# A change to a kernel

A Trainium2 kernel in raw Bass. Each change is traced through the code before it is run; then its result is given, and at the end why.

## The inputs

From the reference program:

~~~python
D_MODEL = 1024
BATCH = 1
SEQ = 1024
DEPTH = 1
DEC_BATCH = 1
DEC_SEQ = 32
PAST_LEN = 256
CHUNK = 64
HEAD_DIM = 64
A_HEADS = D_MODEL // (2 * HEAD_DIM)
A_KV_HEADS = max(1, A_HEADS // 4)
WINDOW = 128
A_PREV_CHUNKS = -(-WINDOW // CHUNK)
A_ROWS = A_PREV_CHUNKS * CHUNK
B_HEADS = D_MODEL // (2 * HEAD_DIM)
B_PREV_CHUNKS = 8
B_ROWS = B_PREV_CHUNKS * CHUNK
REL_CLIP = 128
ROT_DIM = HEAD_DIM // 4
ROPE_THETA = 500000.0
N_GROUPS = 4
EXPERTS_PER_GROUP = 8
TOP_K = 2
EXPERT_FF = D_MODEL // 4
RMS_EPS = 1e-6
MASK_VALUE = -1e30
A_Q = A_HEADS * HEAD_DIM
A_KV = A_KV_HEADS * HEAD_DIM
B_W = B_HEADS * HEAD_DIM
IN_SPLITS = (A_Q, A_Q + A_KV, A_Q + 2 * A_KV, A_Q + 2 * A_KV + B_W, A_Q + 2 * A_KV + 2 * B_W)
IN_WIDTH = A_Q + 2 * A_KV + 3 * B_W
MIX_WIDTH = A_Q + B_W
kernel_name = 'hymba_swa_sink_chunkband_hmoe_step'
~~~

The reference program's inputs, by name, type and shape:

~~~text
x_prompt: float32 [1, 1024, 1024]
x_sample: float32 [1, 32, 1024]
cache_a_k: float32 [1, 1, 128, 2, 64]
cache_a_v: float32 [1, 1, 128, 2, 64]
cache_b_k: float32 [1, 1, 256, 8, 64]
cache_b_v: float32 [1, 1, 256, 8, 64]
norm1: float32 [1, 1024]
w_in: float32 [1, 1024, 2304]
q_norm_a: float32 [1, 64]
k_norm_a: float32 [1, 64]
q_norm_b: float32 [1, 64]
k_norm_b: float32 [1, 64]
sinks_a: float32 [1, 8]
rel_bias_b: float32 [1, 8, 257]
out_norm_a: float32 [1, 512]
out_norm_b: float32 [1, 512]
w_out: float32 [1, 1024, 1024]
norm2: float32 [1, 1024]
w_router_group: float32 [1, 1024, 4]
b_router_group: float32 [1, 4]
w_router_expert: float32 [1, 4, 1024, 8]
b_router_expert: float32 [1, 4, 8]
w_gate: float32 [1, 4, 8, 1024, 256]
w_up: float32 [1, 4, 8, 1024, 256]
w_down: float32 [1, 4, 8, 256, 1024]
~~~

## The kernel

This version passes the check below. Parts that the changes do not touch are left out, as marked.

~~~python
import numpy as np
import concourse.bass as bass
from concourse import mybir
from contextlib import ExitStack
F32 = mybir.dt.float32
BF16 = mybir.dt.bfloat16
I32 = mybir.dt.int32
ALU = mybir.AluOpType
ACT = mybir.ActivationFunctionType
AXX = mybir.AxisListType.X
D = 1024
P = 128
KD = D // P
SEQ, DEC = 1024, 32
NT = SEQ // P + 1
ROWS = NT * P
HD = 64
HEADS = 8
# ... lines 19 to 28 left out
KW = 5 * P
EW = 2 * KD * FF + 2 * D
W_PART = ((0, KD * FF), (KD * FF, 2 * KD * FF), (2 * KD * FF, EW))
FAR = 1 << 20
BIG = 1e30
CHUNK = (512, 256, 512, 512, 512)
Z_BANK = (0, 1, 2, 3, 1)
CHUNK_AT = (0, 4096, 6144, 10240, 14336)
TILE = (0, 1, 2, 3, 4, 5, 6, 8, 7)
PLACE = (0, 1, 2, 3, 4, 5, 6, 8, 7)
# ... lines 39 to 44 stand in the diff
    def enter(self, i, per):
        self.i, self.per, self.k, self.base = i, per, 0, self.base + self.k
    def leave(self, times):
        assert self.k == self.per, (self.k, self.per)
        self.base, self.k, self.i = self.base + times * self.per, 0, None
    def link(self, ins):
        ins.then_inc(self.sem, 1)
        self.k += 1
        v = self.base + self.k
        v = v if self.i is None else self.i * self.per + v
        self.eng.wait_ge(self.sem, v)
# ... lines 56 to 68 left out
def build(nc, d, o):
    ctx = ExitStack()
    with ctx:
        def sem(name):
            return ctx.enter_context(nc.semaphore(name))
# ... lines 74 to 82 left out
        ident = place(P)
        g1 = place(KD)
        norm_from = top[0]
        g64 = place(4 * HD).rearrange("p (a d) -> p a d", d=HD)
# ... lines 87 to 92 left out
        ssx, rsx = place(2), place(2)
        eps = place(1)
        ss26, rs26 = place(26), place(26)
# ... lines 96 to 108 left out
        qt = place(NT * D).rearrange("p (t g c) -> p t g c", t=NT, g=8)
# ... lines 110 to 113 left out
        KC = ROWS + CACHE_B
        ktb = place(4 * KC).rearrange("p (g c) -> p g c", g=4)
        KCA = ROWS + CACHE_A
        kta = place(KCA)
        vb = place((NT + 2) * 512).rearrange("p (t c) -> p t c", t=NT + 2)
        va = place((NT + 1) * P).rearrange("p (t c) -> p t c", t=NT + 1)
        region = top[0]
        w_in = place(KD * sum(CHUNK))
        xt = place(2 * D).rearrange("p (b k c) -> p b k c", b=2, k=KD)
# ... lines 123 to 127 left out
        bm = place(HEADS * KW).rearrange("p (h c) -> p h c", h=HEADS)
# ... lines 129 to 135 left out
        w_out = place(KD * D).rearrange("p (k c) -> p k c", k=KD)
        turned_b = place(D).rearrange("p (k c) -> p k c", k=KD)
        h2_at = top[0]
        h2 = place(2 * D).rearrange("p (b c) -> p b c", b=2)
# ... lines 140 to 142 left out
        xc = place(2 * D).rearrange("p (b c) -> p b c", b=2)
# ... lines 144 to 220 left out
        def bank(n, a=0, b=512):
            return ps[:, n * 512 + a:n * 512 + b]
# ... lines 223 to 231 left out
        s_win = [sem(f"w_in{c}_loaded") for c in range(5)]
        s_win0b = sem("w_in0_second_half_loaded")
        s_gain = sem("norm1_loaded")
        s_suma = sem("sum_matrix_loaded")
        s_xt = [sem(f"xt{j}_loaded") for j in range(2)]
        s_xr = [sem(f"xrow{j}_loaded") for j in range(2)]
# ... lines 238 to 244 stand in the diff
        s_eps = sem("eps_ready")
        s_ssq = [sem("mixer_a_head_squares_summed"), sem("mixer_b_head_squares_summed")]
        s_rsq = [sem("mixer_a_head_rstd_ready"), sem("mixer_b_head_rstd_ready")]
        s_ssx = sem("x_squares_summed")
        s_rsx = sem("x_rstd_ready")
        s_z = sem("z_chunks_made")
        s_zev = sem("z_chunks_copied")
        s_zq = [sem(f"sample_z_part{q}_made") for q in range(4)]
        s_zpc = sem("sample_z_parts_copied")
        s_zna = sem("z_normed_mixer_a")
        s_zn = sem("z_normed_mixer_b")
        s_tr = sem("z_transposed")
        s_tea = sem("transposes_copied_by_act")
        s_tev = sem("transposes_copied_by_dve")
# ... lines 259 to 264 left out
        s_pta = sem("probs_t_copied_by_act")
# ... lines 266 to 307 left out
        s_w = [[sem(f"expert{j}_{part}_loaded") for part in ("half0", "half1", "down")] for j in range(RING)]
# ... lines 309 to 342 left out
        C_TR = 5
# ... lines 344 to 357 left out
        FIRST_OUT = 15
# ... lines 359 to 389 left out
        def first_bias(t, m):
            t = TILE[t]
# ... lines 392 to 394 left out
        def pieces(do, u):
            for t in (u // 16 - 3, u // 16 - 2, u // 16 - 1):
                if 0 <= t < LAST:
# ... lines 398 to 400 left out
        def _(sp_):
            def load_x(t, j):
                sp_.dma_start(xt[:, j], d["xT"][t]).then_inc(s_xt[j], 16)
                sp_.dma_start(xr[:, j], d["x"][t]).then_inc(s_xr[j], 16)
            half = KD * CHUNK[0] // 2
            sp_.dma_start(xt[:, 0], d["xT"][0]).then_inc(s_xt[0], 16)
            sp_.dma_start(w_in[:, 0:half], d["w_in"][:, 0:half]).then_inc(s_win[0], 16)
            sp_.dma_start(xr[:, 0], d["x"][0]).then_inc(s_xr[0], 16)
            sp_.wait_ge(s_win0b, 16)
            def load_two(i):
                for j in range(2):
                    sp_.wait_ge(s_z, i * 10 + (5 * j + 1))
                    sp_.wait_ge(s_ssx, i * 10 + (5 * j + 1))
                    load_x(ORDER[i * 2 + j + 1] if isinstance(i, int) else i * 2 + (j + 1), 1 - j)
# ... lines 415 to 433 stand in the diff
            sp_.dma_start(o["vb_p"], vb[:, 4:8, :]).then_inc(s_kv, 16)
            sp_.dma_start(o["va_p"], va[:, 7, :]).then_inc(s_kv, 16)
            sp_.dma_start(o["kb_s"], ktb[:, :, SEQ:SEQ + DEC]).then_inc(s_kv, 16)
            sp_.dma_start(o["ka_s"], kta[:, SEQ:SEQ + DEC]).then_inc(s_kv, 16)
            sp_.dma_start(o["vb_s"], vb[0:DEC, 8, :]).then_inc(s_kv, 16)
            sp_.dma_start(o["va_s"], va[0:DEC, 8, :]).then_inc(s_kv, 16)
            def store_rows(t):
                sp_.wait_ge(s_x2, 2 * (t + 1))
                sp_.dma_start(o["y"][TILE[t] * P:(TILE[t] + 1) * P, :], row[:, t]).then_inc(s_x2o, 16)
                sp_.wait_ge(s_h2, t + 1)
                sp_.dma_start(h2d[TILE[t] * P:(TILE[t] + 1) * P, :], h2[:, t % 2]).then_inc(s_h2o[t % 2], 16)
            for dst, name in ((c_steps, "steps"), (c_block, "block"), (c_iota, "iota"), (c_row, "row")):
                sp_.dma_start(dst, d[name].partition_broadcast(P)).then_inc(s_rload, 16)
            for dst, name in ((c_valid, "valid"), (c_far, "far"), (c_token, "token"), (c_part, "part"), (tri, "tri"),
                              (ones, "ones")):
                sp_.dma_start(dst, d[name]).then_inc(s_rload, 16)
            def load_expert(e, parts=(0, 1, 2)):
# ... lines 451 to 455 left out
                for part in parts:
                    c0, c1 = W_PART[part]
                    for a, b in ((c0, c0 + D), (c0 + D, c1)) if e % RING == RING - 1 and part == 2 else ((c0, c1),):
                        at = weight_at(e, a)
                        sp_.dma_start(arena[:, at:at + b - a], d["wexp"][e, :, a:b]).then_inc(s_w[e % RING][part], 16)
# ... lines 461 to 468 stand in the diff
                    load_expert(0)
            sp_.wait_ge(s_ob, NU // 2)
            sp_.wait_ge(s_kv, 16 * 8)
            for e in range(1, 5):
# ... lines 473 to 496 left out
        def _(pool):
            nc.gpsimd.memset(eps, EPS).then_inc(s_eps, 1)
            pool.wait_ge(s_gain, 16)
            gain = g1.unsqueeze(2).broadcast_to([P, KD, P])
            def scale_x(wait, j):
                pool.wait_ge(s_xt[j], wait)
                nc.gpsimd.tensor_tensor(xt[:, j], xt[:, j], gain, ALU.mult).then_inc(s_xg, 1)
            scale_x(16, 0)
            with pool.Fori(0, 4) as i:
# ... lines 506 to 514 stand in the diff
            pool.wait_ge(s_tr, C_TR + 4 * NT)
            pool.wait_ge(s_ssx, 1 + 5 * NT)
            pool.wait_ge(s_z, 1 + 5 * NT)
            nc.gpsimd.memset(lt, 0.0).then_inc(s_rm, 1)
            nc.gpsimd.tensor_tensor(sum_r, ident[:, 0:NR], ident[:, HD:HD + NR], ALU.add).then_inc(s_rm, 1)
# ... lines 520 to 529 left out
            def scatter(s):
# ... lines 531 to 534 left out
                pool.indirect_dma_start(
                    out=o["y"], out_offset=bass.IndirectOffsetOnAxis(ap=slot_token[:, s:s + 1], axis=0),
                    in_=yb[:, (s + 1) % 2], in_offset=None, bounds_check=row_bound,
                    oob_is_err=False, compute_op=ALU.add).then_inc(s_add[s % 2], 16)
# ... lines 539 to 553 left out
            with pool.If(nov > 0):
# ... lines 555 to 557 left out
                with pool.Fori(0, NOVER) as i:
                    chain.enter(i, 1)
                    with pool.If(i < nov):
# ... lines 561 to 570 left out
                        pool.indirect_dma_start(
                            out=o["y"], out_offset=bass.IndirectOffsetOnAxis(ap=gidx[:, 0:1], axis=0),
                            in_=yb[:, 0], in_offset=None, bounds_check=row_bound,
                            oob_is_err=False, compute_op=ALU.add).then_inc(v_add, 16)
# ... lines 575 to 581 left out
        def _(act):
            act.sem_inc(s_zev, 5)
            act.sem_inc(s_tea, 2)
            act.sem_inc(s_ssx, 1)
            act.dma_start(g1, d["g1"]).then_inc(s_gain, 16)
            for c in range(5):
                a, n = CHUNK_AT[c], KD * CHUNK[c]
                if c == 0:
                    act.dma_start(w_in[:, n // 2:n], d["w_in"][:, n // 2:n]).then_inc(s_win0b, 16)
                else:
                    act.dma_start(w_in[:, a:a + n], d["w_in"][:, a:a + n]).then_inc(s_win[c], 16)
                if c == 2:
                    act.dma_start(ident, d["ident"]).then_inc(s_const, 16)
                    act.dma_start(g64, d["g64"].partition_broadcast(P)).then_inc(s_const, 16)
# ... lines 596 to 601 left out
            def rstd(out, ms):
                chain.link(nc.scalar.activation(out, ms, ACT.Ln, bias=eps))
                return nc.scalar.activation(out, out, ACT.Exp, scale=-0.5)
            def square_x(wait, sq1, j):
                act.wait_ge(s_xr[j], wait)
                nc.scalar.activation(xr[:, j], xr[:, j], ACT.Square, scale=D ** -0.5,
                                     accum_out=ssx[:, j:j + 1]).then_inc(s_ssx, 5)
                act.wait_ge(s_ssx, sq1)
                rstd(rsx[:, j:j + 1], ssx[:, j:j + 1]).then_inc(s_rsx, 1)
            def part_out(c):
                for q in range(4):
                    act.wait_ge(s_zq[q], c + 1)
                if c >= 2:
                    act.wait_ge(s_z, 5 * (NT - 2) + c)
                nc.scalar.activation(parts[:, c % 2, 0:CHUNK[c]], bank(5 + c % 2, 0, CHUNK[c]), ACT.Copy).then_inc(s_zpc, 1)
            def heads_rstd(m, t1):
                act.wait_ge(s_ssq[m], t1)
                h0, h1 = ((0, 10), (10, 26))[m]
                rstd(rs26[:, h0:h1], ss26[:, h0:h1]).then_inc(s_rsq[m], 1)
            def chunks_out(t5, t4, t1, tt, j):
                act.wait_ge(s_rsx, t1)
                act.wait_ge(s_tr, t4)
                vbt = vb[:, tt, :] if isinstance(tt, int) else vb[:, bass.ds(tt, 1), :].rearrange("p a c -> p (a c)")
                vat = va[:, tt, :] if isinstance(tt, int) else va[:, bass.ds(tt, 1), :].rearrange("p a c -> p (a c)")
                for c, dst in enumerate((z[:, j, 0:512], None, z[:, j, 640:1152], z[:, j, 1152:1664], vbt)):
                    if isinstance(tt, int) and tt == NT - 1:
# ... lines 628 to 633 stand in the diff
                        ins = nc.scalar.activation(vat, bank(1, 128, 256), ACT.Copy, scale=rsx[:, j:j + 1])
                    else:
                        ins = nc.scalar.activation(dst, bank(Z_BANK[c]), ACT.Copy, scale=rsx[:, j:j + 1])
# ... lines 637 to 642 stand in the diff
                nc.scalar.activation(q, bank(5).rearrange("p (g c) -> p g c", g=4), ACT.Copy,
                                     scale=HD ** -0.5).then_inc(s_tea, 1)
                act.wait_ge(s_tr, t4 + C_TR + 3)
                nc.scalar.activation(ktb[:, :, bass.ds(col, P)], bank(6).rearrange("p (g c) -> p g c", g=4),
                                     ACT.Copy).then_inc(s_tea, 1)
            square_x(16, 6, 0)
            chunks_out(0, C_TR - 4, 1, 0, 0)
# ... lines 650 to 652 left out
            act.dma_start(ktb[:, :, ROWS:], d["ckb"]).then_inc(s_cache, 16)
            act.dma_start(kta[:, ROWS:], d["cka"]).then_inc(s_cache, 16)
            act.dma_start(vb[:, NT:, :], d["cvb"]).then_inc(s_cache, 16)
            act.dma_start(va[:, NT, :], d["cva"]).then_inc(s_cache, 16)
            def two_tiles(i):
                for j in range(2):
                    square_x(i * 16 + (16 if j == 0 else 32), i * 10 + (5 * j + 11), 1 - j)
                    tile = ORDER[i * 2 + j + 1] if isinstance(i, int) else i * 2 + (j + 1)
                    turned_tile = ORDER[i * 2 + j] if isinstance(i, int) else i * 2 + j
                    chunks_out(i * 10 + 5 * (j + 1), i * 8 + (4 * j + C_TR), i * 2 + (j + 2), tile, 1 - j)
                    transposes_out(i * 8 + 4 * j, turned_tile, turned_tile * P)
            with act.Fori(0, 3) as i:
                chain.enter(i, 6)
# ... lines 666 to 672 stand in the diff
                for x in s_pv:
                    act.wait_ge(x, v + 1)
                if v >= 2:
                    act.wait_ge(s_ob, v - 1)
                nc.scalar.activation(outt[:, v % 2], pv_ps, ACT.Copy).then_inc(s_ott, 1)
            def copy_pt(u):
# ... lines 679 to 684 left out
                if not rest:
                    act.sem_inc(s_pta, 1)
# ... lines 687 to 689 left out
                c0 = 0
                full = [x for x in rest if x[2] == P]
                ins = None
                if full:
                    c0 = len(full) * P
                    ins = nc.scalar.activation(pt_of(u)[:, cut * P:cut * P + c0], bank(5, 0, c0), ACT.Copy)
# ... lines 696 to 698 left out
                ins.then_inc(s_pta, 1)
            def probs(u):
# ... lines 701 to 706 left out
                nc.scalar.activation(sp[:, u % 4, 0:width], sp[:, u % 4, 0:width], ACT.Exp, scale=-1.0,
                                     bias=shift, accum_out=psum_e[:, t % 2, c:c + 1]).then_inc(s_p, 1)
                if m == 0:
                    if t >= 1:
                        act.wait_ge(s_on, u // 2 - 7)
                    nc.scalar.activation(esink[:, h:h + 1], sinks[:, h:h + 1], ACT.Exp, bias=shift).then_inc(s_es, 1)
            def squares_out(t, parts):
# ... lines 714 to 717 left out
                for m in parts:
                    ins = nc.scalar.activation(junk[:, 512 * m:512 * m + 512], row[:, t, 512 * m:512 * m + 512], ACT.Square,
                                               scale=512 ** -0.5, accum_out=sso[:, m:m + 1])
# ... lines 721 to 723 left out
            def act_pieces(t, g):
                if t == SAMPLE and g in (11, 13):
# ... lines 726 to 728 left out
                    nc.scalar.activation(junk[:, 512 * n:512 * n + 512], bank(6), ACT.Copy).then_inc(s_ppa, 1)
                if g == when(t)["squares"]:
                    act.wait_ge(s_x2, 2 * (t + 1))
                    chain.link(nc.scalar.activation(junk, row[:, t], ACT.Square, scale=D ** -0.5, accum_out=ss2))
                    rstd(rs2, ss2).then_inc(s_s2, 1)
            def turned_out(v):
# ... lines 735 to 737 left out
                kind, t, half = turn
                made, done = ((s_t1, s_ota), (s_t2, s_h2a))[kind]
                act.wait_ge(made, 2 * t + half + 1)
                if kind == 0 and half == 0 and t >= 2:
                    for r in range(2):
                        act.wait_ge(s_r[r], t - 1)
                nc.scalar.activation(turned[t % 2][:, 4 * half:4 * half + 4], bank(5).rearrange("p (g c) -> p g c", g=4),
                                     ACT.Copy).then_inc(done, 1)
            probs(0)
            probs(1)
            for v in range(NV + 3):
# ... lines 749 to 754 stand in the diff
                pieces(act_pieces, 2 * v)
                copy_pt(2 * v - 1)
                if v % 8 == 3 and v >= 8:
                    squares_out(v // 8 - 1, (1,))
# ... lines 759 to 768 left out
            squares_out(LAST, (0, 1))
            act.wait_ge(s_t1, 2 * LAST + 1)
            for r in range(2):
                act.wait_ge(s_r[r], LAST - 1)
            nc.scalar.activation(turned[LAST % 2][:, 0:4], bank(6).rearrange("p (g c) -> p g c", g=4), ACT.Copy).then_inc(s_ota, 1)
# ... lines 774 to 776 left out
            chain.link(nc.scalar.activation(turned[SAMPLE % 2].rearrange("p k c -> p (k c)"), row[:, LAST], ACT.Square, scale=D ** -0.5,
                                            accum_out=ss2))
            rstd(rs2, ss2).then_inc(s_s2, 1)
            act.dma_start(o["y"][TILE[LAST] * P:(TILE[LAST] + 1) * P, :], row[:, LAST]).then_inc(s_x2o, 16)
            act.wait_ge(s_t2, 2 * LAST + 1)
            nc.scalar.activation(turned[LAST % 2][:, 0:4], bank(6).rearrange("p (g c) -> p g c", g=4), ACT.Copy).then_inc(s_h2a, 1)
            act.wait_ge(s_h2, NT)
            act.dma_start(h2d[TILE[LAST] * P:(TILE[LAST] + 1) * P, :], h2[:, LAST % 2]).then_inc(s_h2o[LAST % 2], 16)
# ... lines 785 to 787 left out
            def rows_t_out(s):
                act.wait_ge(s_bx, s + 1)
                nc.scalar.activation(xgt[:, s % 2, 0:4], bank(2).rearrange("p (g c) -> p g c", g=4), ACT.Copy).then_inc(s_xa, 1)
            def expert_out(s):
# ... lines 792 to 797 left out
                nc.scalar.activation(yb[:, (s + 1) % 2, 0:512], bank(5), ACT.Copy).then_inc(s_ya, 1)
            rows_t_out(0)
            for s in range(NSTEP):
# ... lines 801 to 811 left out
                nc.scalar.activation(hdt[:, s % 2], bank(4, 0, FF).rearrange("p (f c) -> p f c", f=2),
                                     ACT.Copy).then_inc(s_hta, 1)
# ... lines 814 to 817 left out
            with act.If(nov > 0):
                for j in range(2):
                    act.wait_ge(s_add[j], 16 * NSTEP // 2)
                with act.Fori(0, NOVER) as i:
                    with act.If(i < nov):
                        act.wait_ge(v_bx, i + 2)
                        nc.scalar.activation(xgt[:, 0, 0:4], bank(2).rearrange("p (g c) -> p g c", g=4), ACT.Copy).then_inc(v_xa, 1)
# ... lines 825 to 827 left out
                        nc.scalar.activation(hdt[:, 0], bank(4, 0, FF).rearrange("p (f c) -> p f c", f=2), ACT.Copy).then_inc(v_hta, 1)
                        act.wait_ge(v_y, i * 2 + 3)
                        act.wait_ge(v_done, i + 1)
                        nc.scalar.activation(yb[:, 0, 0:512], bank(5), ACT.Copy).then_inc(v_ya, 1)
                act.sem_inc(v_left, 1)
        @block.vector
        def _(dve):
            chain = Chain(dve, s_dve)
            link = chain.link
            dve.sem_inc(s_tev, 2)
            dve.wait_ge(s_const, 16 * 5)
            def norm_z(t5, tt, t1, j):
                zj = z[:, j]
                zh = zj.rearrange("p (h c) -> p h c", c=HD)
                sqh = sq.rearrange("p (h c) -> p h c", c=HD)
                def scaled(m, gains):
                    h0, h1 = ((0, 10), (10, 26))[m]
                    part = slice(h0 * HD, h1 * HD)
                    dve.wait_ge(s_zev, t5 + (2, 4)[m] + 5)
                    link(nc.vector.tensor_tensor(sq[:, part], zj[:, part], zj[:, part], ALU.mult))
                    link(nc.vector.tensor_reduce(ss26[:, h0:h1], sqh[:, h0:h1], AXX, ALU.add))
                    nc.vector.tensor_scalar(ss26[:, h0:h1], ss26[:, h0:h1], 1.0 / HD, None, ALU.mult).then_inc(s_ssq[m], 1)
                    dve.wait_ge(s_rsq[m], t1)
                    link(nc.vector.tensor_tensor(sqh[:, h0:h1], zh[:, h0:h1],
                                                 rs26[:, h0:h1].unsqueeze(2).broadcast_to([P, h1 - h0, HD]), ALU.mult))
                    for a, (i0, i1) in gains:
                        ins = nc.vector.tensor_tensor(zh[:, i0:i1], sqh[:, i0:i1],
                                                      g64[:, a:a + 1, :].broadcast_to([P, i1 - i0, HD]), ALU.mult)
                    return ins
                link(scaled(0, ((0, (0, 8)), (1, (8, 10)))))
                rp = rope[:, tt, :] if isinstance(tt, int) else rope[:, bass.ds(tt, 1), :].rearrange("p a c -> p (a c)")
                cos = rp[:, 0:8].unsqueeze(1).broadcast_to([P, 10, 8])
                sin = rp[:, 8:16].unsqueeze(1).broadcast_to([P, 10, 8])
                x1, x2 = zh[:, 0:10, 0:8], zh[:, 0:10, 8:16]
                tmp = sqh[:, 0:10]
                nc.vector.tensor_tensor(tmp[:, :, 0:8], x1, cos, ALU.mult)
                nc.vector.tensor_tensor(tmp[:, :, 8:16], x2, sin, ALU.mult)
                nc.vector.tensor_tensor(tmp[:, :, 16:24], x2, cos, ALU.mult)
# ... lines 866 to 872 stand in the diff
                dve.wait_ge(s_tr, t4 + C_TR + 4)
                q = qt[:, PLACE[tt], 4:8, :] if isinstance(tt, int) else qt[:, bass.ds(tt, 1), 4:8, :].rearrange("p a g c -> p (a g) c")
                nc.vector.tensor_scalar(q, bank(7).rearrange("p (g c) -> p g c", g=4), HD ** -0.5, None,
                                        ALU.mult).then_inc(s_tev, 1)
            norm_z(0, 0, 1, 0)
            def two_tiles(i):
                for j in range(2):
                    tile = ORDER[i * 2 + j + 1] if isinstance(i, int) else i * 2 + (j + 1)
                    turned_tile = ORDER[i * 2 + j] if isinstance(i, int) else i * 2 + j
                    norm_z(i * 10 + 5 * (j + 1), tile, i * 2 + (j + 2), 1 - j)
                    transposes_out(i * 8 + 4 * j, turned_tile, turned_tile * P)
            with dve.Fori(0, 3) as i:
                chain.enter(i, 16)
# ... lines 886 to 892 stand in the diff
                    return
                _, _, _, _, tiles, _ = unit_info(u)
                cut = (len(tiles) + 1) // 2
                dve.wait_ge(s_pt, u + 1)
# ... lines 897 to 900 left out
            def divide(v):
# ... lines 902 to 907 left out
                if m == 0:
                    dve.wait_ge(s_es, v + 2)
                    link(nc.vector.tensor_tensor(r2, s2, esink[:, h:h + 2], ALU.add))
# ... lines 911 to 915 left out
                a = 512 * m + h * HD
                nc.vector.tensor_tensor(row[:, t, a:a + P].rearrange("p (h c) -> p h c", c=HD),
                                        o_ps.rearrange("p (h c) -> p h c", c=HD),
                                        r2.unsqueeze(2).broadcast_to([P, 2, HD]), ALU.mult).then_inc(s_on, 1)
# ... lines 920 to 926 stand in the diff
                                                   ALU.mult, ALU.mult).then_inc(s_og, 1)
            def residual(t, n, b):
                dve.wait_ge(s_op, 2 * t + n + 1)
                if n == 0:
                    dve.wait_ge(s_xc[t % 2], 16 * (t // 2 + 1))
                nc.vector.tensor_tensor(row[:, t, 512 * n:512 * n + 512], bank(b),
                                        xc[:, t % 2, 512 * n:512 * n + 512], ALU.add).then_inc(s_x2, 1)
            def logits_t_out(t):
# ... lines 935 to 938 left out
                for r in range(2):
                    ins = nc.vector.tensor_copy(lt[r * HD:r * HD + NR], bank(6, 0, P)[r * HD:r * HD + NR])
                ins.then_inc(s_lt, 1)
            def logits_out(t):
                dve.wait_ge(s_lg, t + 1)
                nc.vector.tensor_tensor(logits[:, t], bank(6, 256, 256 + NR), rbias, ALU.add).then_inc(s_rv, 1)
            def dve_pieces(t, g):
# ... lines 946 to 948 left out
                if g == when(t)["norm"]:
# ... lines 950 to 953 left out
                    nc.vector.scalar_tensor_tensor(h2[:, t % 2], row[:, t], rs2, g2, ALU.mult, ALU.mult).then_inc(s_h2, 1)
# ... lines 955 to 959 left out
            def biased(u):
# ... lines 961 to 971 left out
                add = bm[:, h, b0:b0 + width] if m else maska[:, b0:b0 + width]
                nc.vector.tensor_tensor_reduce(
                    out=sp[:, u % 4, 0:width], in0=ps[:, at:at + width], in1=add, scale=-1.0,
                    scalar=nsinks[:, h:h + 1] if m == 0 else 3e38, op0=ALU.add, op1=ALU.min,
                    accum_out=negm[:, t % 2, c:c + 1]).then_inc(s_sp, 1)
            link(nc.vector.tensor_scalar(nsinks, sinks, -1.0, None, ALU.mult))
            biased(0)
            biased(1)
            for v in range(NV + 3):
                copy_pt(2 * v - 2)
                biased(2 * v + 2)
# ... lines 983 to 988 stand in the diff
                pieces(dve_pieces, 2 * v + 1)
                pieces(dve_logits, 2 * v + 1)
            dve.wait_ge(s_rload, 16 * 10)
            tt_, ts_, red = nc.vector.tensor_tensor, nc.vector.tensor_scalar, nc.vector.tensor_reduce
            def wide(x, n):
                return x.broadcast_to([P, x.shape[1], n])
            def top_one(values, best, scratch, at, hot, iota, n):
                link(red(best, values, AXX, ALU.max))
                link(tt_(scratch, values, wide(best, n), ALU.is_lt))
                link(ts_(scratch, scratch, 1000.0, None, ALU.mult))
                link(tt_(scratch, scratch, iota, ALU.add))
                link(red(at, scratch, AXX, ALU.min))
                link(tt_(hot, iota, wide(at, n), ALU.is_equal))
            def choose_group(t0, t1):
# ... lines 1003 to 1006 left out
                top_one(gl, gmx_, geq_, idx_, goh_, c_iota[:, 0:NG].unsqueeze(1).broadcast_to([P, n, NG]), NG)
                tt_(gex_, gl, wide(gmx_, NG), ALU.subtract).then_inc(s_gx, 1)
                link(ts_(geq_, goh_, BIG, -BIG, ALU.mult, ALU.add))
# ... lines 1010 to 1018 left out
            def choose_second(t0, t1):
# ... lines 1020 to 1023 left out
                tt_(mb[:, t0:t1], eq_, wide(c_valid[:, t0:t1].unsqueeze(2), NE), ALU.mult).then_inc(s_mb, 1)
# ... lines 1025 to 1060 left out
            def block_masks(n0, n1, block_, hot, done):
                link(tt_(hot, pairs(slotbf, n0, n1, NSTEP), c_block.unsqueeze(1).broadcast_to([P, n1 - n0, NSTEP]), ALU.is_equal))
                tt_(block_[:, :, 0], hot, pairs(c_token, n0, n1, NSTEP), ALU.mult)
                tt_(block_[:, :, 1], hot, pairs(w12, n0, n1, NSTEP), ALU.mult).then_inc(done, 1)
# ... lines 1065 to 1067 left out
            nc.vector.tensor_copy(turned[LAST % 2][:, 4:8], bank(7).rearrange("p (g c) -> p g c", g=4)).then_inc(s_otv, 1)
# ... lines 1069 to 1078 left out
            dve.wait_ge(s_h2o[LAST % 2], 16 * (LAST // 2))
            dve.wait_ge(s_t2, 2 * (LAST - 1))
            nc.vector.scalar_tensor_tensor(h2[:, LAST % 2], row[:, LAST], rs2, g2, ALU.mult, ALU.mult).then_inc(s_h2, 1)
# ... lines 1082 to 1084 left out
            nc.vector.tensor_copy(turned[LAST % 2][:, 4:8], bank(7).rearrange("p (g c) -> p g c", g=4)).then_inc(s_h2v, 1)
# ... lines 1086 to 1097 left out
            def count_blocks():
# ... lines 1099 to 1108 left out
                red(bexp, cmpb, AXX, ALU.add).then_inc(s_bx1, 1)
# ... lines 1110 to 1137 left out
            for s in range(NSTEP):
                dve.wait_ge(s_sil, s + 1)
                nc.vector.scalar_tensor_tensor(hd[:, s % 2], bank(s % 2, FF, 2 * FF), slot_weight[:, s:s + 1],
                                               sil[:, s % 2], ALU.mult, ALU.mult).then_inc(s_h, 1)
# ... lines 1142 to 1158 left out
            with dve.If(nov > 0):
                for j in range(2):
                    dve.wait_ge(s_add[j], 16 * NSTEP // 2)
                with dve.Fori(0, NOVER) as i:
                    with dve.If(i < nov):
# ... lines 1164 to 1166 left out
                        nc.vector.scalar_tensor_tensor(hd[:, 0], bank(0, FF, 2 * FF), over_weight[:, bass.ds(i, 1)],
                                                       sil[:, 0], ALU.mult, ALU.mult).then_inc(v_h, 1)
# ... lines 1169 to 1173 left out
        def _(pe):
            mm = nc.tensor.matmul
            pe.sem_inc(s_z, 1)
            pe.sem_inc(s_tr, C_TR)
            pe.sem_inc(v_y, 1)
            pe.sem_inc(v_bx, 1)
# ... lines 1180 to 1188 stand in the diff
                    for k in range(KD):
                        if first and c == 0 and k == KD // 2:
                            pe.wait_ge(s_win0b, 16)
                        a = CHUNK_AT[c] + k * CHUNK[c]
                        ins = mm(bank(Z_BANK[c], 0, CHUNK[c]), xt[:, j, k, :], w_in[:, a:a + CHUNK[c]],
                                 start=(k == 0), stop=(k == KD - 1))
                    ins.then_inc(s_z, 1)
            def project_sample():
                pe.wait_ge(s_xg, NT - 1)
                pe.wait_ge(s_suma, 16)
                pe.wait_ge(s_tea, 2 * NT - 4)
                def parts_of(c):
                    if c >= 2:
                        pe.wait_ge(s_zpc, c - 1)
                    for k in range(KD):
                        a, q = CHUNK_AT[c] + k * CHUNK[c], k % 4 * DEC
                        ins = mm(bank(5 + c % 2, 0, CHUNK[c])[q:q + DEC], xt[:, 1, k, 0:DEC], w_in[:, a:a + CHUNK[c]],
# ... lines 1206 to 1208 left out
                def sum_of(c):
                    pe.wait_ge(s_zpc, c + 1)
                    pe.wait_ge(s_zev, 5 * (NT - 2) + {1: 5, 4: 7}.get(c, c + 1))
                    mm(bank(Z_BANK[c], 0, CHUNK[c]), sum_a, parts[:, c % 2, 0:CHUNK[c]], start=True, stop=True).then_inc(s_z, 1)
# ... lines 1213 to 1217 left out
            def transposes(t2, t1, j):
                pe.wait_ge(s_zna, t1)
                for c0, n, bk, at, freed, v in ((0, 4, 5, 0, s_tea, 1), (512, 1, 4, 0, s_tev, 1),
                                                (1152, 4, 6, 0, s_tea, 2), (640, 4, 7, 0, s_tev, 2)):
                    if c0 == 1152:
                        pe.wait_ge(s_zn, t1)
                    pe.wait_ge(freed, t2 + v)
                    for g in range(n):
                        ins = nc.tensor.transpose(bank(bk, at + g * P, at + g * P + P), z[:, j, c0 + g * P:c0 + g * P + P], ident)
                    ins.then_inc(s_tr, 1)
            project(0, 1, 0, first=True)
            pe.wait_ge(s_const, 16 * 5)
            with pe.Fori(0, 3) as i:
                for j in range(2):
                    project(i * 10 + 5 * (j + 1), i * 2 + (j + 2), 1 - j)
# ... lines 1233 to 1243 stand in the diff
                t, m, h, segs, _, width = unit_info(2 * v)
                if v >= 1:
                    wide = unit_info(2 * v - 1 if m == 0 else 2 * v)[5] > 512
                    if wide or v >= 2:
# ... lines 1248 to 1251 left out
                for col, n in segs:
                    for k0, k1 in ((0, min(n, 512)), (512, n)):
                        if k0 < k1:
                            runs.append((c + k0, k1 - k0, col + k0))
                    c += n
                for i in range(len(runs)):
                    for r in range(2):
                        a = r * HD
# ... lines 1260 to 1265 left out
                        q = qt[a:a + HD, t, 4 * m + p, :]
# ... lines 1267 to 1270 left out
            def transpose_probs(u):
# ... lines 1272 to 1275 left out
                if u >= 1:
                    pe.wait_ge(s_ptv, u)
                    pe.wait_ge(s_pta, u)
                cut = (len(tiles) + 1) // 2
                for i, (c, _, n) in enumerate(tiles):
                    dst = bank(4, i * P, i * P + P) if i < cut else bank(5, (i - cut) * P, (i - cut) * P + P)
                    ins = nc.tensor.transpose(dst[0:n], sp[:, u % 4, c:c + n], ident)
                ins.then_inc(s_pt, 1)
            def values(v):
# ... lines 1285 to 1288 left out
                pe.wait_ge(s_pta, 2 * v + 2)
# ... lines 1290 to 1299 left out
            def pair_back(v):
# ... lines 1301 to 1306 left out
                nc.tensor.transpose(o_ps, outt[:, v % 2], ident).then_inc(s_ob, 1)
# ... lines 1308 to 1312 left out
            def router(t):
                if t == LAST:
                    pe.wait_ge(s_h2a, 2 * LAST + 1)
# ... lines 1316 to 1328 left out
            def turn_logits(t):
# ... lines 1330 to 1333 left out
                mm(bank(6, 256, 256 + NR), lt, sum_r, start=True, stop=True).then_inc(s_lg, 1)
            def pe_pieces(t, g):
                if t == SAMPLE and g in (11, 13):
# ... lines 1337 to 1343 left out
                    for c in range(KD):
                        q = c % 4 * DEC
                        ins = mm(bank(6)[q:q + DEC], turned[t % 2][:, c, 0:DEC], w_out[:, c, 512 * n:512 * n + 512],
# ... lines 1347 to 1349 left out
                if t == SAMPLE and g in (12, 14):
                    n = (g - 12) // 2
                    pe.wait_ge(s_ppa, n + 1)
                    mm(bank(6), sum_c, junk[:, 512 * n:512 * n + 512], start=True, stop=True).then_inc(s_op, 1)
                part = None if t == SAMPLE else weights_of(t, g)
# ... lines 1355 to 1361 stand in the diff
                        if t >= 2:
                            pe.wait_ge(s_rv, t - 1)
                    if n == 1 and c0 == 0:
                        pe.wait_ge(s_x2, 2 * t + 1)
# ... lines 1366 to 1371 stand in the diff
            def route_pieces(t, g):
                if g == when(t)["router"]:
                    router(t)
# ... lines 1375 to 1380 stand in the diff
                kind, t, half = turn
                pe.wait_ge(s_pta, min(2 * v - 1, NU))
                if half == 0:
                    pe.wait_ge((s_og, s_h2)[kind], (2 * (t + 1), t + 1)[kind])
                else:
                    pe.wait_ge((s_ota, s_h2a)[kind], 2 * t + 1)
                if kind == 1:
                    turn_h2(t, half, 5)
                    return
                for c in range(4):
                    k = 4 * half + c
# ... lines 1392 to 1411 stand in the diff
                transpose_probs(2 * v - 1)
                pieces(pe_pieces, 2 * v + 1)
# ... lines 1414 to 1421 stand in the diff
            pe.wait_ge(s_rv, LAST)
            for half in range(2):
                for c in range(4):
                    k = 4 * half + c
                    ins = nc.tensor.transpose(bank(6 + half, c * P, c * P + P), row[:, LAST, k * P:k * P + P], ident)
                ins.then_inc(s_t1, 1)
            keep_busy(3)
            pe.wait_ge(s_ota, 2 * LAST + 1)
            pe.wait_ge(s_otv, 1)
            def last_out(n, c0=0, c1=KD):
                for c in range(c0, c1):
                    ins = mm(bank(6 + n), turned[LAST % 2][:, c], w_out[:, c, 512 * n:512 * n + 512], start=(c == 0), stop=(c == KD - 1))
                return ins
            def positions(t0, t1):
                for t in range(t0, t1):
                    for s in range(t + 1):
                        ins = mm(ps[:, t * NE:t * NE + NE], tri if s == t else ones, mb[:, s], start=(s == 0), stop=(s == t))
# ... lines 1439 to 1518 left out
            mm(ps[0:1, 7 * 512:7 * 512 + P], bexp, ident, start=True, stop=True).then_inc(s_bx2, 1)
# ... lines 1520 to 1653 left out
~~~

## The check

Each version is built for the chip and then run in the instruction-level simulator with its race detector on. The run must end, and the outputs must be finite and agree with the reference within bounds. A version can fail by a data race, a semaphore race, a deadlock, NaN or inf, wrong values, a read of memory that it has not written, or a refusal by the build. The simulator fills memory that was never written with NaN and refuses most reads of bytes that still belong to an earlier tile.

## Change 1, to the kernel above

~~~diff
--- before.py
+++ after.py
@@ -39,6 +39,12 @@
 SAMPLE, LAST = NT - 2, NT - 1
 ORDER = (0, 1, 2, 3, 4, 5, 6, 8, 7)
 EARLY = NT - 2
+LATE_PARTS = {1: (3, 1), 2: (3, 1), 3: (3, 1), 4: (3, 1), 5: (3, 1), 6: (3, 1), 7: (3, 2),
+              9: (4, 1), 10: (4, 1), 11: (4, 3), 12: (4, 2), 13: (4, 1)}
+LATE_COPY = {8: 3, 14: 4}
+LATE_NORM = {9: 0, 10: 1, 13: 2, 14: 3, 15: 4}
+LATE_ROOT = 12
+LATE_TURN = {3: 0, 5: 1, 17: 2, 19: 3}
 class Chain:
     def __init__(self, eng, sem):
         self.eng, self.sem, self.base, self.k, self.i, self.per = eng, sem, 0, 0, None, 0
@@ -238,7 +244,8 @@
         s_cache = sem("caches_loaded")
         s_mask = sem("masks_loaded")
         s_bload = sem("bias_loaded")
-        s_cload = sem("stage_c_weights_loaded")
+        s_cload = sem("stage_c_vectors_loaded")
+        s_wout = sem("w_out_halves_loaded")
         s_xc = [sem(f"residual{j}_loaded") for j in range(2)]
         s_rload = sem("routing_constants_loaded")
         s_xg = sem("xt_scaled")
@@ -415,19 +422,26 @@
             with sp_.Fori(0, 3) as i:
                 load_two(i)
             load_two(3)
+            sp_.wait_ge(s_z, 1 + 5 * (NT - 1) + 1)
+            sp_.dma_start(bm[:, 0:6], d["bias"][:, 0:6]).then_inc(s_bload, 16)
             sp_.wait_ge(s_z, 1 + 5 * (NT - 1) + 2)
-            sp_.dma_start(bm, d["bias"]).then_inc(s_bload, 16)
-            sp_.wait_ge(s_z, 1 + 5 * NT)
+            sp_.dma_start(bm[:, 6:HEADS], d["bias"][:, 6:HEADS]).then_inc(s_bload, 16)
+            sp_.wait_ge(s_z, 1 + 5 * (NT - 1) + 3)
             sp_.wait_ge(s_ssx, 1 + 5 * NT)
-            sp_.wait_ge(s_zn, NT)
-            sp_.wait_ge(s_tr, C_TR + 4 * NT)
+            sp_.wait_ge(s_zna, NT)
+            sp_.wait_ge(s_tr, C_TR + 4 * (NT - 1))
             sp_.dma_start(g_o, d["g_o"].partition_broadcast(P)).then_inc(s_cload, 16)
-            sp_.dma_start(w_out, d["w_out"]).then_inc(s_cload, 16)
             sp_.dma_start(g2, d["g2"].partition_broadcast(P)).then_inc(s_cload, 16)
             sp_.dma_start(wr, d["wr"]).then_inc(s_cload, 16)
             sp_.dma_start(sum_c, d["sum4"]).then_inc(s_cload, 16)
-            sp_.wait_ge(s_tea, 2 + 2 * NT)
-            sp_.wait_ge(s_tev, 2 + 2 * NT)
+            sp_.wait_ge(s_tr, C_TR + 4 * (NT - 1) + 2)
+            sp_.dma_start(xc[:, 0], d["x"][TILE[0]]).then_inc(s_xc[0], 16)
+            for half, done in ((0, 4), (1, 5)):
+                sp_.wait_ge(s_z, 1 + 5 * (NT - 1) + done)
+                sp_.dma_start(w_out[:, 4 * half:4 * half + 4], d["w_out"][:, 4 * half:4 * half + 4]).then_inc(s_wout, 16)
+            sp_.wait_ge(s_tr, C_TR + 4 * NT)
+            sp_.wait_ge(s_tea, 4 + 2 * NT)
+            sp_.wait_ge(s_tev, 2 * NT)
             sp_.wait_ge(s_zev, 5 + 5 * NT)
             sp_.dma_start(o["kb_p"], ktb[:, :, SEQ - 512:SEQ]).then_inc(s_kv, 16)
             sp_.dma_start(o["ka_p"], kta[:, SEQ - P:SEQ]).then_inc(s_kv, 16)
@@ -461,8 +475,8 @@
             for t in range(NT):
                 if t >= 2:
                     sp_.wait_ge(s_x2, 2 * (t - 1))
-                sp_.dma_start(xc[:, t % 2], d["x"][TILE[t]]).then_inc(s_xc[t % 2], 16)
                 if t >= 1:
+                    sp_.dma_start(xc[:, t % 2], d["x"][TILE[t]]).then_inc(s_xc[t % 2], 16)
                     store_rows(t - 1)
                 if t == 6:
                     sp_.wait_ge(s_x2o, 16 * 6)
@@ -506,9 +520,9 @@
                 scale_x(i * 16 + 16, 1)
                 scale_x(i * 16 + 32, 0)
             pool.wait_ge(s_mask, 16 * 2)
-            pool.wait_ge(s_bload, 16)
             ends = maskb.rearrange("p (b c) -> p b c", b=5)[:, 0:5:4, :]
             for h in range(HEADS):
+                pool.wait_ge(s_bload, 16 if h < 6 else 32)
                 both = bm[:, h].rearrange("p (b c) -> p b c", b=5)[:, 0:5:4, :]
                 nc.gpsimd.tensor_tensor(both, both, ends, ALU.add).then_inc(s_bm, 1)
             pool.wait_ge(s_zn, NT)
@@ -628,6 +642,8 @@
                         for n in ((0, 1) if c == 0 else (c + 1,)):
                             if n < 5:
                                 part_out(n)
+                    if isinstance(tt, int) and tt == ORDER[-1] and c >= 3:
+                        continue
                     act.wait_ge(s_z, t5 + c + 2)
                     if c == 1:
                         nc.scalar.activation(z[:, j, 512:640], bank(1, 0, 128), ACT.Copy, scale=rsx[:, j:j + 1])
@@ -637,6 +653,24 @@
                     ins.then_inc(s_zev, 1)
                     if c in (2, 3):
                         heads_rstd(c - 2, t1)
+            def late_out(c):
+                act.wait_ge(s_z, 5 * (NT - 1) + c + 2)
+                dst = z[:, 0, 1152:1664] if c == 3 else vb[:, ORDER[-1], :]
+                nc.scalar.activation(dst, bank(6), ACT.Copy, scale=rsx[:, 0:1]).then_inc(s_zev, 1)
+            def late_turned_out(n):
+                t = ORDER[-1]
+                q = qt[:, PLACE[t]]
+                act.wait_ge(s_tr, C_TR + 4 * (NT - 1) + n + 1)
+                four = bank(5).rearrange("p (g c) -> p g c", g=4)
+                if n == 0:
+                    ins = nc.scalar.activation(q[:, 0:4], four, ACT.Copy, scale=HD ** -0.5)
+                elif n == 1:
+                    ins = nc.scalar.activation(kta[:, t * P:t * P + P], bank(5, 0, P), ACT.Copy)
+                elif n == 2:
+                    ins = nc.scalar.activation(ktb[:, :, t * P:t * P + P], four, ACT.Copy)
+                else:
+                    ins = nc.scalar.activation(q[:, 4:8], four, ACT.Copy, scale=HD ** -0.5)
+                ins.then_inc(s_tea, 1)
             def transposes_out(t4, tt, col):
                 act.wait_ge(s_tr, t4 + C_TR + 1)
                 q = qt[:, PLACE[tt], 0:4, :] if isinstance(tt, int) else qt[:, bass.ds(tt, 1), 0:4, :].rearrange("p a g c -> p (a g) c")
@@ -666,7 +700,6 @@
                 two_tiles(i)
                 chain.leave(3)
             two_tiles(3)
-            transposes_out(4 * (NT - 1), ORDER[-1], ORDER[-1] * P)
             def pair_out(v):
                 if not 0 <= v < NV:
                     return
@@ -749,6 +782,12 @@
                 pair_out(v - 3)
                 copy_pt(2 * v - 2)
                 turned_out(v)
+                if v in LATE_TURN:
+                    late_turned_out(LATE_TURN[v])
+                if v in LATE_COPY:
+                    late_out(LATE_COPY[v])
+                if v == LATE_ROOT:
+                    heads_rstd(1, NT)
                 if v % 8 == 3 and v >= 8:
                     squares_out(v // 8 - 1, (0,))
                 probs(2 * v + 2)
@@ -866,7 +905,28 @@
                 link(nc.vector.tensor_tensor(tmp[:, :, 24:32], x1, sin, ALU.mult))
                 nc.vector.tensor_tensor(x1, tmp[:, :, 0:8], tmp[:, :, 8:16], ALU.subtract)
                 nc.vector.tensor_tensor(x2, tmp[:, :, 16:24], tmp[:, :, 24:32], ALU.add).then_inc(s_zna, 1)
+                if isinstance(tt, int) and tt == ORDER[-1]:
+                    return
                 scaled(1, ((2, (10, 18)), (3, (18, 26)))).then_inc(s_zn, 1)
+            def late_norm(n):
+                zb = z[:, 0, 640:1664]
+                zh = zb.rearrange("p (h c) -> p h c", c=HD)
+                sb = h2[:, 1]
+                sh = sb.rearrange("p (h c) -> p h c", c=HD)
+                if n == 0:
+                    dve.wait_ge(s_zev, 5 * NT + 4)
+                    link(nc.vector.tensor_tensor(sb, zb, zb, ALU.mult))
+                elif n == 1:
+                    link(nc.vector.tensor_reduce(ss26[:, 10:26], sh, AXX, ALU.add))
+                    nc.vector.tensor_scalar(ss26[:, 10:26], ss26[:, 10:26], 1.0 / HD, None, ALU.mult).then_inc(s_ssq[1], 1)
+                elif n == 2:
+                    dve.wait_ge(s_rsq[1], NT)
+                    link(nc.vector.tensor_tensor(sh, zh, rs26[:, 10:26].unsqueeze(2).broadcast_to([P, 16, HD]), ALU.mult))
+                elif n == 3:
+                    nc.vector.tensor_tensor(zh[:, 8:16], sh[:, 8:16], g64[:, 3:4, :].broadcast_to([P, 8, HD]), ALU.mult)
+                else:
+                    nc.vector.tensor_tensor(zh[:, 0:8], sh[:, 0:8], g64[:, 2:3, :].broadcast_to([P, 8, HD]),
+                                            ALU.mult).then_inc(s_zn, 1)
             def transposes_out(t4, tt, col):
                 dve.wait_ge(s_tr, t4 + C_TR + 2)
                 nc.vector.tensor_copy(kta[:, bass.ds(col, P)], bank(4, 0, P)).then_inc(s_tev, 1)
@@ -886,7 +946,6 @@
                 two_tiles(i)
                 chain.leave(3)
             two_tiles(3)
-            transposes_out(4 * (NT - 1), ORDER[-1], ORDER[-1] * P)
             dve.wait_ge(s_mask, 16 * 2)
             def copy_pt(u):
                 if not 0 <= u < NU:
@@ -920,7 +979,7 @@
             def norm_out(t):
                 dve.wait_ge(s_so, t + 1)
                 if t == 0:
-                    dve.wait_ge(s_cload, 16 * 5)
+                    dve.wait_ge(s_cload, 16 * 4)
                 for m in range(2):
                     part = row[:, t, 512 * m:512 * m + 512]
                     nc.vector.scalar_tensor_tensor(part, part, rso[:, m:m + 1], g_o[:, 512 * m:512 * m + 512],
@@ -983,6 +1042,8 @@
                 pieces(dve_pieces, 2 * v)
                 divide(v - 3)
                 copy_pt(2 * v - 1)
+                if v in LATE_NORM:
+                    late_norm(LATE_NORM[v])
                 biased(2 * v + 3)
                 if v % 8 == 3 and v >= 8:
                     norm_out(v // 8 - 1)
@@ -1180,9 +1241,9 @@
             def keep_busy(n, b=2):
                 for _ in range(n):
                     mm(bank(b, 0, P), ident, ident, start=True, stop=True)
-            def project(t5, t1, j, first=False):
+            def project(t5, t1, j, first=False, chunks=5):
                 pe.wait_ge(s_xg, t1)
-                for c in range(5):
+                for c in range(chunks):
                     if first:
                         pe.wait_ge(s_win[c], 16)
                     pe.wait_ge(s_zev, t5 + {1: 5, 4: 7}.get(c, c + 1))
@@ -1233,11 +1294,31 @@
                     transposes(i * 4 + 2 * j, i * 2 + (j + 1), j)
             project_sample()
             transposes(2 * (NT - 3), NT - 2, 0)
-            project(5 * (NT - 1), NT, 0)
+            project(5 * (NT - 1), NT, 0, chunks=3)
             transposes(2 * (NT - 2), NT - 1, 1)
-            transposes(2 * (NT - 1), NT, 0)
-            pe.wait_ge(s_zev, 5 * NT + 3)
-            keep_busy(6)
+            def late_part(v):
+                if v not in LATE_PARTS:
+                    return
+                c, n = LATE_PARTS[v]
+                k0 = sum(m for u, (b, m) in LATE_PARTS.items() if b == c and u < v)
+                if c == 4 and k0 == 0:
+                    pe.wait_ge(s_zev, 5 * NT + 4)
+                for k in range(k0, k0 + n):
+                    a = CHUNK_AT[c] + k * CHUNK[c]
+                    ins = mm(bank(6), xt[:, 0, k, :], w_in[:, a:a + CHUNK[c]], start=(k == 0), stop=(k == KD - 1))
+                if k0 + n == KD:
+                    ins.then_inc(s_z, 1)
+            def late_turn(n):
+                if n < 2:
+                    pe.wait_ge(s_zna, NT)
+                else:
+                    pe.wait_ge(s_zn, NT)
+                if n >= 1:
+                    pe.wait_ge(s_tea, 2 * NT + n)
+                c0, blocks = ((0, 4), (512, 1), (1152, 4), (640, 4))[n]
+                for g in range(blocks):
+                    ins = nc.tensor.transpose(bank(5, g * P, g * P + P), z[:, 0, c0 + g * P:c0 + g * P + P], ident)
+                ins.then_inc(s_tr, 1)
             def scores(v):
                 if v >= NV:
                     return
@@ -1355,7 +1436,9 @@
                 if part is not None:
                     n, c0, c1 = part
                     if n == 0 and c0 == 0:
-                        pe.wait_ge(s_cload, 16 * 5)
+                        pe.wait_ge(s_cload, 16 * 4)
+                        pe.wait_ge(s_wout, 16)
+                        pe.wait_ge(s_zev, 5 * NT + 5)
                         pe.wait_ge(s_ota, 2 * t + 2)
                         if t >= 1:
                             pe.wait_ge(s_x2, 2 * t)
@@ -1366,6 +1449,8 @@
                         if t >= 1:
                             pe.wait_ge(s_lt, t)
                     for c in range(c0, c1):
+                        if t == 0 and n == 0 and c == 4:
+                            pe.wait_ge(s_wout, 32)
                         ins = mm(bank(6), turned[t % 2][:, c], w_out[:, c, 512 * n:512 * n + 512], start=(c == 0), stop=(c == KD - 1))
                     if c1 == KD:
                         ins.then_inc(s_op, 1)
@@ -1375,6 +1460,10 @@
                 if g == when(t)["logits"]:
                     turn_logits(t)
             def turn_rows(v):
+                if v in LATE_TURN:
+                    pe.wait_ge(s_pta, 2 * v - 1)
+                    late_turn(LATE_TURN[v])
+                    return
                 turn = turn_of(v)
                 if turn is None:
                     return
@@ -1392,20 +1481,26 @@
                     ins = nc.tensor.transpose(bank(5, c * P, c * P + P), row[:, t, k * P:k * P + P], ident)
                 ins.then_inc(s_t1, 1)
             def rows_turned(v):
+                if v in LATE_TURN:
+                    pe.wait_ge(s_tea, 2 * NT + LATE_TURN[v] + 1)
                 turn = turn_of(v)
                 if turn is not None:
                     kind, t, half = turn
                     pe.wait_ge((s_ota, s_h2a)[kind], 2 * t + half + 1)
             pe.wait_ge(s_cache, 16 * 4)
-            pe.wait_ge(s_zev, 5 * NT + 5)
+            pe.wait_ge(s_zev, 5 * NT + 3)
             scores(0)
             for v in range(NV + 3):
                 if v == 1:
-                    pe.wait_ge(s_tea, 2 + 2 * NT)
-                    pe.wait_ge(s_tev, 2 + 2 * NT)
+                    pe.wait_ge(s_tea, 2 * NT)
+                    pe.wait_ge(s_tev, 2 * NT)
+                if v + 1 == 8 * LAST:
+                    pe.wait_ge(s_tea, 2 * NT + 4)
+                    pe.wait_ge(s_zev, 5 * NT + 5)
                 transpose_probs(2 * v - 2)
                 scores(v + 1)
                 turn_rows(v)
+                late_part(v)
                 pieces(pe_pieces, 2 * v)
                 pair_back(v - 3)
                 rows_turned(v)
@@ -1414,8 +1509,6 @@
                 values(v - 2)
                 pieces(route_pieces, 2 * v)
                 pieces(route_pieces, 2 * v + 1)
-                if 1 <= v < FIRST_OUT:
-                    keep_busy(14 if v == 11 else 5 - v // 4, 6)
             turn_logits(SAMPLE)
             keep_busy(16)
             pe.wait_ge(s_og, 2 * NT)
~~~

### Trace

1. Hunks, in order.
- Tables `LATE_PARTS`, `LATE_COPY`, `LATE_NORM`, `LATE_ROOT` and `LATE_TURN` place the last tile's leftover work at values of `v`.
- `s_wout` is a new semaphore, and `s_cload` loses one of its five DMAs.
- Sync queue: `bm` is loaded in two DMAs on `s_bload`. The vectors move earlier. `xc[:, 0]` moves earlier. `w_out` is loaded in two DMAs on `s_wout`. The `s_tea`, `s_tev` counts change.
- Sync loop: the `xc` load is skipped at t = 0.
- GpSimd waits on `s_bload` at 16 for heads 0 to 5 and at 32 for heads 6 and 7.
- ScalarE: `chunks_out` skips chunks 3 and 4 of the last tile. `late_out` (bank 6) and `late_turned_out` (bank 5) are added. The final `transposes_out` is removed.
- VectorE: `norm_z` returns early for the last tile. `late_norm` uses `h2[:, 1]` as scratch. The final `transposes_out` is removed. `norm_out` waits for 64.
- TensorE: `project(..., chunks=3)`, `late_part`, `late_turn`, new waits before `w_out` use. The `keep_busy` calls are removed.

2. Which tile is deferred? `ORDER[-1]` is 7, in buffer 0, and `PLACE[7]` is 8. In `two_tiles(3)` the tiles are 8 (j = 0, buffer 1) and then 7 (j = 1, buffer 0). The `Fori` trips carry non-integer tiles up to 6, so `tt == ORDER[-1]` fires only once. `rsx[:, 0:1]`, `z[:, 0]` and `xt[:, 0]` are the right buffers. Tile 7's queries sit at place 8, first scored at v = 64.

3. Counts for `s_z` and `s_zev`. `s_z` starts at 1, eight tiles add 40, three chunks give 44, and the late chunks give 45 and 46. `late_out(3)` waits for 40+3+2 = 45 and `late_out(4)` for 46. `s_zev` starts at 5, +40 +3 = 48 = `5 * NT + 3`, which is the wait before `scores(0)`. `late_out` makes it 49 and 50. `late_part` for chunk 4 waits for 49, and `late_norm(0)` waits for 49. All agree.

4. Counts for `s_tea`, `s_tev` and `s_tr`. ScalarE starts at 2 and adds 16 over eight tiles, giving 18 = `2 * NT`; the late four give 22 = `4 + 2 * NT`. `s_tev` ends at 18, which the sync queue and the v = 1 wait ask for. `s_tr` is 5+32 = 37, then 38 to 41. `late_turned_out(n)` waits for 37+n+1. These agree.

5. Does bank 6 hold two things at once? Chunk 3 runs at v = 1 to 7 with 1+1+1+1+1+1+2 = 8 blocks, and is read by `late_out(3)` at v = 8. Chunk 4 runs at v = 9 to 13 with 1+1+3+2+1 = 8, starting only after `s_zev` 49. The first output product waits `s_zev, 5 * NT + 5`. The old fillers in bank 6 ended below `FIRST_OUT` = 15 and are gone. That closes bank 6.

6. Can the late pieces deadlock? `late_norm(1)` at v = 10 raises `s_ssq[1]` to 9, `heads_rstd(1, NT)` at v = 12 raises `s_rsq[1]`, and `late_norm(2)` at v = 13 waits for 9. `s_zn` comes at v = 15, before `late_turn(2)` at v = 17. TensorE waits for `late_turned_out` in `rows_turned(v)`, while ScalarE issues it in the same v after `copy_pt(2 * v - 2)`, whose transposes TensorE has already issued. No cycle shows. `turn_of` is left out, so whether it also claims 17 or 19 cannot be read.

7. Bank 5 for `late_turn`: the line `pe.wait_ge(s_pta, 2 * v - 1)` waits for the preceding probability copy. `rows_turned` waits `2 * NT + LATE_TURN[v] + 1` before `transpose_probs(2 * v - 1)` reuses the bank. Closed.

8. Overlays on `w_in` and `xt`. Chunk 3 occupies 10240 to 14336 and chunk 4 14336 to 18432 of the region. The two `w_out` halves wait for `s_z` 45 and 46. `xt[:, 0]` is read until v = 13, and `w_in` chunks until the same. Exact starts of `w_out`, `turned_b`, `h2` and `xc` depend on left-out lines, so no fault is shown there. `bm` is 8*640 = 5120; six heads are 3840, below chunk 0's end at 4096 if it starts the region, fitting the wait for chunk 0 alone.

9. Is `s_bload` sound? The sync queue does:
`sp_.wait_ge(s_z, 1 + 5 * (NT - 1) + 1)`, DMA of heads 0:6 with `.then_inc(s_bload, 16)`, `sp_.wait_ge(s_z, 1 + 5 * (NT - 1) + 2)`, DMA of heads 6:8 with `.then_inc(s_bload, 16)`.
Nothing waits for the first DMA before the second is issued; the second wait is for one 256-column projection only. The first moves 128*3840*4 = 1.97 MB, the second 128*1280*4 = 0.66 MB. Both can be in flight.

10. GpSimd then does `pool.wait_ge(s_bload, 16 if h < 6 else 32)`. At h = 0 the value 16 is meant to be the first DMA. The Trainium skill's DMA page says a DMA's 16 are separate increments from up to 16 engines that finish independently, and that with two DMAs in flight on one semaphore a wait for the earlier one can pass on the later one's early increments; it asks for one semaphore per in-flight slot. Could same-queue issue order save it? The page states completion is not FIFO per issuing engine. GpSimd has no other wait covering these bytes: `s_mask` concerns the masks. So the wait for 16 can be met by different increments, and `bm[:, 0]` may be read and rewritten while it is being loaded.

11. Same question for `s_wout`. Half 0 is issued after `s_z` 45 (v = 7), half 1 after 46 (v = 13), with no wait for half 0 between. TensorE waits `s_wout, 16` and then, at c == 4, 32. The wait for 16 is again open to both DMAs, though six trips separate their issue in practice.

12. Do printed waits of the unchanged kernel use partial counts this way? `s_const` is waited at 16*5, `s_cache` at 16*4, `s_mask` at 16*2, `s_rload` at 16*10: whole totals. The `s_xc`, `s_h2o` and `s_w` families are split by slot or part. `s_cload` at 16*4 matches g_o, g2, wr and sum_c, a total. The two new partial waits are therefore the odd ones.

13. `xc[:, 0]`: one early DMA raises `s_xc[0]` to 16, and the loop issues t = 2 onward after `s_x2`. Counts match `16 * (t // 2 + 1)`.

14. Ranking: the partial wait on `s_bload` comes first, as stage B begins, and holds on every schedule as an unordered pair of increments; `s_wout` repeats it later. Unseen overlays are only possible faults. The forecast is a semaphore race on `s_bload`.

Verdict before the run: it fails with a semaphore race (chance of passing: 12 in 100).

### Result

The version failed with a semaphore race.

~~~text
SemaphoreRace: Pool (I-418) waits for semaphore $115 bias_loaded >= 16, which can be met by SP (I-100) (incremented it to 16) and also by SP (I-102) (incremented it to 32): on hardware the wait may pass after either.
~~~

## Trying a fix

Steps 9 and 10 found it: semaphore $115 is `s_bload`, I-418 the Pool wait for 16, I-100 and I-102 the two `bm` DMAs on SP. Each load needs its own semaphore. The same slip on `s_wout`, named in step 11, is mended too.

~~~diff
--- before.py
+++ after.py
@@ -245,6 +245,7 @@
         s_mask = sem("masks_loaded")
         s_bload = sem("bias_loaded")
+        s_bload_late = sem("bias_last_heads_loaded")
         s_cload = sem("stage_c_vectors_loaded")
-        s_wout = sem("w_out_halves_loaded")
+        s_wout = [sem(f"w_out_half{j}_loaded") for j in range(2)]
         s_xc = [sem(f"residual{j}_loaded") for j in range(2)]
         s_rload = sem("routing_constants_loaded")
@@ -426,5 +427,5 @@
             sp_.dma_start(bm[:, 0:6], d["bias"][:, 0:6]).then_inc(s_bload, 16)
             sp_.wait_ge(s_z, 1 + 5 * (NT - 1) + 2)
-            sp_.dma_start(bm[:, 6:HEADS], d["bias"][:, 6:HEADS]).then_inc(s_bload, 16)
+            sp_.dma_start(bm[:, 6:HEADS], d["bias"][:, 6:HEADS]).then_inc(s_bload_late, 16)
             sp_.wait_ge(s_z, 1 + 5 * (NT - 1) + 3)
             sp_.wait_ge(s_ssx, 1 + 5 * NT)
@@ -439,5 +440,5 @@
             for half, done in ((0, 4), (1, 5)):
                 sp_.wait_ge(s_z, 1 + 5 * (NT - 1) + done)
-                sp_.dma_start(w_out[:, 4 * half:4 * half + 4], d["w_out"][:, 4 * half:4 * half + 4]).then_inc(s_wout, 16)
+                sp_.dma_start(w_out[:, 4 * half:4 * half + 4], d["w_out"][:, 4 * half:4 * half + 4]).then_inc(s_wout[half], 16)
             sp_.wait_ge(s_tr, C_TR + 4 * NT)
             sp_.wait_ge(s_tea, 4 + 2 * NT)
@@ -523,5 +524,5 @@
             ends = maskb.rearrange("p (b c) -> p b c", b=5)[:, 0:5:4, :]
             for h in range(HEADS):
-                pool.wait_ge(s_bload, 16 if h < 6 else 32)
+                pool.wait_ge(s_bload if h < 6 else s_bload_late, 16)
                 both = bm[:, h].rearrange("p (b c) -> p b c", b=5)[:, 0:5:4, :]
                 nc.gpsimd.tensor_tensor(both, both, ends, ALU.add).then_inc(s_bm, 1)
@@ -1438,5 +1439,5 @@
                     if n == 0 and c0 == 0:
                         pe.wait_ge(s_cload, 16 * 4)
-                        pe.wait_ge(s_wout, 16)
+                        pe.wait_ge(s_wout[0], 16)
                         pe.wait_ge(s_zev, 5 * NT + 5)
                         pe.wait_ge(s_ota, 2 * t + 2)
@@ -1451,5 +1452,5 @@
                     for c in range(c0, c1):
                         if t == 0 and n == 0 and c == 4:
-                            pe.wait_ge(s_wout, 32)
+                            pe.wait_ge(s_wout[1], 16)
                         ins = mm(bank(6), turned[t % 2][:, c], w_out[:, c, 512 * n:512 * n + 512], start=(c == 0), stop=(c == KD - 1))
                     if c1 == KD:
~~~

Each of the four loads then raises a semaphore of its own to 16, and every wait asks for that full count, so no other DMA can meet it. Two more semaphores are taken from the 256 on the core, of which some are reserved, and the number already in use is not printed. A second fault may have been hidden, most likely in overlays that rest on left-out placements, such as the scratch in `h2[:, 1]` or the early `xc[:, 0]` load. Passing is the likelier outcome. Chance of passing: 72 in 100.

The patched version passed the check.

The pass confirms that separate semaphores on the two `bm` loads clear the reported race, and shows no second fault behind it in the simulator; the patched version was not run on a chip. The patch cures the fault: it keeps both splits and their overlap, adds no order beyond the four loads' own waits, and costs two semaphores. "Each load needs its own semaphore" is stricter than the rule: a wait for the total of both `bm` loads, 32, before head 0 would be sound as well, though head 0 would then wait for both. The `s_wout` hunks were not tested alone, so that half is not proven by a run.

## Why change 1 failed

The skill's DMA page names the hazard, and it records stale reads on trn2 where two DMAs in flight shared a semaphore. When two DMAs share a semaphore, an increment that a wait did not count is safe only when ordered after the wait or after the increments that it counted; the second load's were ordered after neither. Before the change one DMA loaded all of `bm`, so 16 was the whole total.

The trace in hindsight. The trace's forecast was right, and steps 9 and 10 decided it.

One slip: step 1's "The `keep_busy` calls are removed" is too broad. Two are removed, while `keep_busy(16)` and `keep_busy(3)` stay.

Step 12's list leaves out `sp_.wait_ge(s_x2o, 16 * 6)`, a partial count too; the later stores on the sync queue are issued after that wait, so a partial count alone is not the fault.

Step 9's megabytes assume four-byte elements, which left-out lines set. Step 8 says that it rests on left-out lines, and step 6 says so of `turn_of`.

Step 11's `s_wout` fault was not run as a failure; the patched version has one semaphore per half. Its pass settles the overlay and deadlock doubts in the simulator only.

To carry over. When DMAs share a semaphore, as when a change splits one load into pieces, check every wait below the full total: the increments that it does not count must be ordered after the wait or after the increments that it counts. Where they are not, order them so, give each DMA its own semaphore, or wait for the full total.
